# A change to a kernel

A Trainium2 kernel in raw Bass. Each change is traced through the code before it is run; then its result is given, and at the end why.

## The inputs

From the reference program:

~~~python
D_MODEL = 2048
BATCH = 1
SEQ = 1024
DEPTH = 1
CHUNK = 64
HEAD_DIM = 64
N_HEADS = 16
N_KV_HEADS = 2
GROUP = N_HEADS // N_KV_HEADS
ATTN_WIDTH = N_HEADS * HEAD_DIM
KV_WIDTH = N_KV_HEADS * HEAD_DIM
WINDOW = 128
WINDOW_CHUNKS = WINDOW // CHUNK
BAND = WINDOW_CHUNKS * CHUNK
N_BUCKETS = 32
MAX_DISTANCE = 128
CONV_WIDTH = D_MODEL // 2
CONV_K = 3
D_MIX = ATTN_WIDTH + CONV_WIDTH
SPLIT_SIZES = (ATTN_WIDTH, KV_WIDTH, KV_WIDTH, ATTN_WIDTH,
               CONV_WIDTH, CONV_WIDTH, CONV_WIDTH, CONV_WIDTH)
SPLIT_POINTS = tuple(int(s) for s in np.cumsum(SPLIT_SIZES)[:-1])
IN_COLS = int(sum(SPLIT_SIZES))
EPS = 1e-6
NEG = -1e30
kernel_name = "hymba_swa_sink_shortconv_t5bias"
_drawn_inputs = setup_inputs
def setup_inputs(seed: int = 0) -> dict:
    key = jax.random.key(seed)
    ks = jax.random.split(key, 9)
    f32 = jnp.float32
    x = jax.random.normal(ks[0], (BATCH, SEQ, D_MODEL), f32)
    norm_w = 1.0 + 0.02 * jax.random.normal(ks[1], (DEPTH, D_MODEL), f32)
    w_in = jax.random.normal(ks[2], (DEPTH, D_MODEL, IN_COLS), f32) * D_MODEL ** -0.5
    sinks = jax.random.normal(ks[3], (DEPTH, N_HEADS), f32)
    conv_w = jax.random.normal(ks[4], (DEPTH, CONV_K, CONV_WIDTH), f32) * CONV_K ** -0.5
    conv_b = 0.01 * jax.random.normal(ks[5], (DEPTH, CONV_WIDTH), f32)
    w_out = jax.random.normal(ks[6], (DEPTH, D_MIX, D_MODEL), f32) * D_MIX ** -0.5
    rel_bias = 0.5 * jax.random.normal(ks[7], (N_BUCKETS, N_HEADS), f32)
    final_norm_w = 1.0 + 0.02 * jax.random.normal(ks[8], (D_MODEL,), f32)
    return {"x": x, "norm_w": norm_w, "w_in": w_in, "sinks": sinks,
            "conv_w": conv_w, "conv_b": conv_b, "w_out": w_out,
            "rel_bias": rel_bias, "final_norm_w": final_norm_w}
def setup_inputs(seed=0):
    import zlib
    import numpy as np
    out = dict(_drawn_inputs(seed))
    spreads = {}
    factors = {'norm_w': 3.449, 'sinks': 64.0, 'conv_b': 61.587, 'final_norm_w': 8.186, 'rel_bias': 5.706}
    for name, (base, spread) in spreads.items():
        noise = np.random.default_rng([zlib.crc32(name.encode()), seed]).standard_normal(out[name].shape)
        drawn = base * np.exp(spread * noise) if base else spread * noise
        out[name] = __import__('jax').numpy.asarray(drawn.astype(out[name].dtype))
    for name, factor in factors.items():
        out[name] = (out[name] * factor).astype(out[name].dtype)
    return out
~~~

## The kernel

This version passes the check below. Parts that the changes do not touch are left out, as marked.

~~~python
import math
from contextlib import ExitStack
import numpy as np
import concourse.bass as bass
from concourse import mybir
F32 = mybir.dt.float32
F32R = mybir.dt.float32r
ALU = mybir.AluOpType
ACT = mybir.ActivationFunctionType
AX_X = mybir.AxisListType.X
P = 128
D = 2048
S = 1024
CHUNK = 64
HEAD = 64
# ... lines 16 to 21 left out
TAPS = 3
BUCKETS = 32
MAX_DISTANCE = 128
EPS = 1e-6
NEG = -1e30
SCALE = 1.0 / math.sqrt(HEAD)
REL = 192
LB = BAND + 1
N = 512
ST = S // P
KT = D // P
HK = KT // 2
QP = HK // 2
UNITS = S // CHUNK * KVH
GROUPS = CONV // P
# ... lines 37 to 41 left out
GATES, QKV, CONV0, OUT0, OUT1 = 0, 1, 2, 6, 7
BLOCKS = 8
ORDER = [(2, 1, 3, 6, 7, 5, 4)] + [(2, 1, 6, 7, 5, 3, 4)] * 5 + [(1, 2, 3, 6, 7, 5, 4), (2, 1, 6, 7, 5, 3, 4)]
AT = [{p: i for i, p in enumerate(o)} for o in ORDER]
ON_CHIP = (GATES, OUT0)
W_HOME = {1: (0, 0), 2: (0, 1), 3: (0, 1), 6: (0, 0), 7: (0, 0), 5: (1, 0), 4: (1, 1)}
X_HOME = {1: (0, 0), 2: (0, 1), 3: (1, 1), 6: (1, 1), 7: (0, 0), 5: (1, 0), 4: (1, 1)}
WIDE = (4, 5, 4, 4, 4, 4, 4, 4)
LEN = 7 * QP
STEPS = BLOCKS * LEN
# ... lines 52 to 57 stand in the diff
QKV_PARTS = (2, 3, 5, 6)
QKV_STORES = (4, 7, 11, 14)
UNIT0 = CONV0 * LEN + 5
UNIT = 12
def at(b, p, q=0):
    return b * LEN + AT[b][p] * QP + q
def place(n):
    return n // LEN, ORDER[n // LEN][n % LEN // QP], n % QP
def copy_count(b, p, t):
    return sum(3 * w for w in WIDE[:b]) + COPIED[b].index(p) * WIDE[b] + t + 1
def sum_count(b, p, t):
    return sum(4 * w for w in WIDE[:b]) + ADDED[b].index(p) * WIDE[b] + t + 1
def tiles_done(b, p, t):
    return sum(7 * (w - 1) for w in WIDE[:b]) + AT[b][p] * (WIDE[b] - 1) + t + 1
BANK, BANK_BEFORE = {}, {}
def _banks():
    held, free, loose = {}, [0, 1, 2, 3, 4, 5], []
    for b in range(BLOCKS):
# ... lines 76 to 81 left out
        for p in ORDER[b]:
# ... lines 83 to 87 left out
            goes_on = {6: 1, 7: 6}.get(p)
            if p == 3 and b not in ON_CHIP:
                goes_on = 5
            mine = []
            for t in range(WIDE[b]):
                if goes_on:
                    k = BANK[b, goes_on, t]
# ... lines 95 to 100 left out
                BANK[b, p, t] = k
                BANK_BEFORE[b, p, t] = held.get(k)
                held[k] = (b, p, t)
                mine.append(k)
            free += loose
            loose = []
            if not (p in (1, 6) or (p == 5 and b not in ON_CHIP)):
                loose = mine
_banks()
def is_parted(n):
    return n < QP
X_PLACE, X_BEFORE, X_TURN, S_TURN = {}, {}, {}, {}
def x_pair(n):
    return (n + 2) % 4
def _slots():
    holder, loads, stores = {}, {}, {}
    for n in range(STEPS):
        b = n // LEN
# ... lines 119 to 175 left out
def t5_one_hot():
    rel = np.arange(REL) - (BAND - 1)
    n = -rel
    half = BUCKETS // 2
# ... lines 180 to 188 left out
def build(nc, x, norm_w, w_in, sinks, conv_w, conv_b, w_out, rel_bias, final_norm_w, one_hot, out):
    ctx = ExitStack()
    with ctx:
        def sem(name):
            return ctx.enter_context(nc.semaphore(name))
# ... lines 194 to 207 left out
        X = 184 * KB
        x_main = sb("x_main", [P, XH, 2, N], X, F32R)
        x_far = [sb(f"x_far{i}", [P, 2, 2, N], Z + (48 + 8 * i) * KB, F32R) for i in range(2)]
        M = 204 * KB
        ident = sb("ident", [P, P], M)
        cols = sb("cols", [P, (TAPS + 1) * GROUPS + KT], M + 512)
        small = sb("small", [P, 128], M + 704)
        ssq = sb("ssq", [P, ST, 4], M + 1216)
        scratch = sb("scratch", [P, N], M + 1344)
# ... lines 217 to 251 left out
        y_back = [raw[:, 1, 0:HK, :].rearrange("p (t a) c -> p t (a c)", t=4),
                  z[:, 1, 0:HK, :].rearrange("p (t a) c -> p t (a c)", t=4)]
        final_row = raw[:, 0, 0:4, :].rearrange("p a c -> p (a c)")
# ... lines 255 to 263 left out
        y_ssq = small[:, 40:48]
        y_var = small[:, 48:56]
        y_rstd = small[:, 56:64]
        sink_row = small[:, 64:80]
        banks = ctx.enter_context(nc.psum_tensor("banks", [P, 8, N], F32))
# ... lines 269 to 307 left out
        step_done = sem("step_done")
        tile_done = sem("tile_done")
        copy_ready = sem("copy_ready")
        sum_ready = sem("sum_ready")
# ... lines 312 to 354 left out
        y_squared = sem("y_squared")
# ... lines 356 to 358 left out
        y_weighted = sem("y_weighted")
        y_var_ready = sem("y_var_ready")
        y_rstd_ready = sem("y_rstd_ready")
        y_final = sem("y_final")
        y_final_act = sem("y_final_act")
        out_stored = sem("out_stored")
# ... lines 365 to 368 left out
        out_v = out[0].rearrange("(t p) d -> p t d", p=P)
# ... lines 370 to 391 left out
        def wait_raw(engine, b, c, q):
            parts = sum(2 if CONV0 <= i < OUT0 else 1 for i in range(b + 1))
# ... lines 394 to 401 left out
        def _(sp):
# ... lines 403 to 429 left out
            def load_x(n):
                b, p, q = place(n)
                made = GATES if b < OUT0 else OUT0
# ... lines 433 to 485 left out
            def load_qk(u):
# ... lines 487 to 489 left out
                for c in range(2):
                    half = slice(c * HEAD, (c + 1) * HEAD)
# ... lines 492 to 532 left out
            def load_back(h):
                for i in ((1, 2) if h else (0, 3)):
                    sp.wait_ge(y_stored[i], 16)
                if h == 0:
                    sp.wait_ge(w_lo_ready, at(OUT1, 5, QP - 1) + 1)
                sp.dma_start(y_back[h], y_v[:, 4 * h:4 * h + 4, :]).then_inc(y_back_loaded[h], 16)
            def load_final_row():
                sp.wait_ge(w_lo_ready, at(OUT1, 7, 1) + 1)
                sp.dma_start(final_row, bass.AP(tensor=final_norm_w.tensor, offset=0, ap=[[0, P], [1, D]])
                             ).then_inc(final_row_loaded, 16)
            def store_out_1(t):
                sp.wait_ge(y_final, t + 1)
                sp.dma_start(out_v[:, 4 + t, 3 * N:], e[:, 1, t, :]).then_inc(out_stored, 16)
                sp.dma_start(out_v[:, 4 + t, 2 * N:3 * N], e[:, 2, t, :]).then_inc(out_stored, 16)
            def store_out_0(t):
                sp.wait_ge(y_final, 4 + 2 * t + 1)
                sp.dma_start(out_v[:, t, 3 * N:], e[:, 3, t, :]).then_inc(out_stored, 16)
                sp.wait_ge(y_final, 4 + 2 * t + 2)
                sp.dma_start(out_v[:, t, 2 * N:3 * N], e[:, 0, t, :]).then_inc(out_stored, 16)
# ... lines 552 to 586 left out
            for n in range(-3, STEPS):
# ... lines 588 to 593 left out
                for quarter in range(4):
# ... lines 595 to 660 left out
                    elif b == OUT1:
# ... lines 662 to 678 left out
                if n + 2 < STEPS:
                    b, p, q = place(n + 2)
                    if b + 1 < BLOCKS:
                        if p == 3:
                            load_raw(b + 1, 0, QP + q)
                        elif p == 7:
                            load_raw(b + 1, 0, q)
                        elif p == 5:
                            load_raw(b + 1, 1, q)
                        elif p == 4:
# ... lines 689 to 697 stand in the diff
            pool.memset(minus_half, -0.5).then_inc(constants_made, 1)
            pool.wait_ge(constants_made, 1)
            pool.affine_select(out=ident[:, :], in_=ident[:, :], compare_op=ALU.not_equal, fill=1.0, base=0,
                               pattern=[[-1, P]], channel_multiplier=1).then_inc(constants_made, 1)
            pool.wait_ge(constants_made, 2)
            def x_inv_std(tiles, turn):
                pool.wait_ge(x_squared, 7 + 2 * turn)
                pool.wait_ge(cols_ready, 4)
                pool.tensor_tensor(x_var[:, tiles], x_ssq[:, tiles], x_ssq_lo[:, tiles], ALU.add).then_inc(x_var_ready, 1)
                pool.wait_ge(x_var_ready, 2 * turn + 1)
                pool.tensor_scalar(x_var[:, tiles], x_var[:, tiles], 1.0 / D, EPS, ALU.mult, ALU.add
# ... lines 709 to 728 left out
            def more_s1():
                pool.wait_ge(more_loaded[2], 16)
                pool.wait_ge(more_loaded[3], 16)
                pool.tensor_tensor(a21, a21, a22, ALU.add).then_inc(more_s_ready, 1)
            def more_s2():
                pool.wait_ge(more_lo_ready, AT[QKV][1] + 1)
                pool.wait_ge(more_s_ready, 1)
                pool.tensor_tensor(a11, a21, a11, ALU.subtract).then_inc(more_s_ready, 1)
            def more_s4():
                pool.wait_ge(more_lo_ready, AT[QKV][2] + 1)
                pool.wait_ge(more_s_ready, 2)
                pool.tensor_tensor(a12, a12, a11, ALU.subtract).then_inc(more_s_ready, 1)
            def more_s3():
                pool.wait_ge(more_lo_ready, AT[QKV][6] + 1)
                pool.wait_ge(more_s_ready, 3)
                pool.tensor_tensor(a11, a22, a11, ALU.subtract).then_inc(more_s_ready, 1)
            def store_y(i, c, h):
                p = (ORDER[OUT0][1], 5, 5, 4)[i]
                pool.wait_ge(y_begun, 16 * ST)
                pool.wait_ge(sum_ready, sum_count(OUT0, p, 3))
                pool.dma_start(y_v[:, 4 * h:4 * h + 4, c * N:(c + 1) * N], e[:, i, :, :], accum_op=ALU.add
# ... lines 750 to 756 stand in the diff
            for n in range(-2, STEPS):
                for quarter in range(4):
                    if (n, quarter) in VAR_AT:
                        t = VAR_AT[n, quarter]
                        x_inv_std(slice(t, t + 1), TILES1.index(t) + 1)
                    for l in X_LO_AT.get((n, quarter), ()):
# ... lines 763 to 769 left out
                b, p, q = place(n + 2) if n + 2 < STEPS else (BLOCKS, 0, 0)
# ... lines 771 to 780 left out
                for l in (2 * n + 3, 2 * n + 4):
                    if l < 2 * STEPS and l // (2 * LEN) == OUT0:
                        store_x(pool, l // 2, l % 2)
                if n == at(OUT0, 3):
                    store_y(0, 0, 0)
                if n == OUT1 * LEN + 1:
                    pool.wait_ge(step_done, n)
                    store_y(1, 1, 1)
                if n == OUT1 * LEN + 3:
                    pool.wait_ge(step_done, n)
                    store_y(2, 0, 1)
                if n == OUT1 * LEN + 5:
                    pool.wait_ge(step_done, n)
                    store_y(3, 1, 0)
            for i in range(ST):
                y_inv_std(i)
        @block.scalar
        def _(act):
            def w_hi(n):
# ... lines 800 to 811 left out
                if n >= NW:
                    act.wait_ge(step_done, n - NW + 1)
                k = h * HK + 2 * q
                act.activation(w_ring[:, n % NW, :, 0, :], raw[:, c, k:k + 2, :], ACT.Copy).then_inc(w_hi_ready, 1)
            def x_hi(n, i):
# ... lines 817 to 819 left out
                made = 0 if b == GATES else 1
# ... lines 821 to 827 left out
                elif p == 6:
                    act.wait_ge(t2_ready, QP * made + q + 1)
                elif p == 7:
                    act.wait_ge(t3_ready, QP * made + q + 1)
                elif p == 5:
                    act.wait_ge(t1_ready, t1_count(b, q))
                else:
                    act.wait_ge(t4_ready, QP * made + q + 1)
                for was, j in X_BEFORE[n, i]:
                    act.wait_ge(step_done, was + 1)
                    if was // LEN in ON_CHIP and not is_parted(was):
                        act.wait_ge(x_stored[was // LEN == OUT0][S_TURN[was, j][0]], S_TURN[was, j][1])
                act.activation(x_halves(n)[i][:, 0, :], z[:, h, kt16, :], ACT.Copy).then_inc(x_hi_ready, 1)
            def square_x0(c, t):
# ... lines 842 to 846 left out
                act.activation(square, x_cols[c][:, t, :], ACT.Square,
                               accum_out=(x_ssq if c else x_ssq_lo)[:, t:t + 1]).then_inc(x_squared, 1)
            def square_x(t):
                i = TILES1.index(t)
                act.wait_ge(x_part_loaded[(1, 2, 0, 5)[t - 4]], 32 if t == 7 else 48)
                for c in range(2):
                    act.wait_ge(x_squared, 7 + 2 * i + c)
                    act.activation(square, x_tile[t][c], ACT.Square,
                                   accum_out=(x_ssq if c else x_ssq_lo)[:, t:t + 1]).then_inc(x_squared, 1)
            def scale_x_lo(t):
                act.wait_ge(x_rstd_ready, 1 + TILES1.index(t) + 1)
                act.activation(x_tile[t][0], x_tile[t][0], ACT.Copy, scale=x_rstd[:, t:t + 1]).then_inc(x_scaled_lo, 1)
            def scale_x_hi(t):
                act.wait_ge(x_rstd_ready, 1 + TILES1.index(t) + 1)
                act.activation(x_tile[t][1], x_tile[t][1], ACT.Copy, scale=x_rstd[:, t:t + 1]).then_inc(x_scaled_hi, 1)
# ... lines 862 to 866 left out
            def park_hi(j):
# ... lines 868 to 873 left out
                act.wait_ge(x_lo_ready, x_index(at(GATES, 5, j // 2), j % 2) + 1)
                act.activation(z[:, 1, j, :].bitcast(F32R), z[:, 0, HK + j, :], ACT.Copy).then_inc(park_hi_ready, 1)
            def copy_out(b, p, t):
# ... lines 877 to 910 left out
                if t < WIDE[b] - 1:
                    act.wait_ge(tile_done, tiles_done(b, p, t))
                else:
                    act.wait_ge(step_done, at(b, p, QP - 1) + 1)
                act.activation(e_tile(b, to, t), banks[:, BANK[b, p, t], :], ACT.Copy).then_inc(copy_ready, 1)
            def tanh_gate(i, half):
                to = (1, 0, 0, 0)[i]
                p = (ORDER[GATES][1], 5, 5, 4)[i]
                act.wait_ge(sum_ready, sum_count(GATES, p, 3))
# ... lines 920 to 945 left out
            def qkv_hi(i):
# ... lines 947 to 953 left out
                if QKV_KEYS[i]:
                    act.activation(stage_more[:, :].bitcast(F32R), e_more[:, i, :], ACT.Copy).then_inc(qkv_hi_ready, 1)
            def exp_logits(u):
# ... lines 957 to 959 left out
                for j in range(PAIRS):
                    op = act.activation(probs[:, j, :], logits[u % 2][:, j, :], ACT.Exp, bias=row_min[:, j:j + 1],
                                        scale=-1.0, accum_out=row_sum[:, j:j + 1])
# ... lines 963 to 967 left out
            def turn_p(u):
                act.wait_ge(probs_turned, u + 1)
                act.activation(pt_hi[:, :], pt_ps, ACT.Copy).then_inc(pt_hi_ready, 1)
# ... lines 971 to 976 left out
            def tanh_conv(b, h):
                if h:
                    act.wait_ge(sum_ready, sum_count(b, 5, 3))
                    act.wait_ge(conv_step, conv_count(b, 1))
                    act.activation(e[:, 0, 0:2, :], e[:, 1, 2:4, :], ACT.Tanh, scale=0.5).then_inc(conv_tanh, 1)
                else:
                    act.wait_ge(sum_ready, sum_count(b, 4, 3))
                    act.wait_ge(conv_step, conv_count(b, 8))
                    act.activation(e[:, 2, 0:2, :], e[:, 3, 2:4, :], ACT.Tanh, scale=0.5).then_inc(conv_tanh, 1)
            def square_y(r, i, t):
                c, h = ((0, 0), (1, 1), (0, 1), (1, 0))[i]
                if i < 2:
                    act.wait_ge(resid_added[i], t // 2 + 1)
                elif i == 2:
                    act.wait_ge(sum_ready, sum_count(OUT1, 3, t))
                else:
                    act.wait_ge(sum_ready, sum_count(OUT1, 4, t))
                if r > 0:
                    act.wait_ge(y_squared, r)
                act.activation(scratch[:, :], e[:, i, t, :], ACT.Square, accum_out=ssq[:, 4 * h + t, c:c + 1]
                               ).then_inc(y_squared, 1)
            def square_back(r, h, t):
                act.wait_ge(y_back_loaded[h], 16)
                act.wait_ge(y_squared, r)
                act.activation(square_dump, y_back[h][:, t, :], ACT.Square, accum_out=ssq[:, 4 * h + t, 2:3]
                               ).then_inc(y_squared, 1)
            def scale_back(h, t):
                act.wait_ge(y_rstd_ready, 4 * (1 - h) + t + 1)
                act.wait_ge(y_weighted, (4 if h else 8) + t + 1)
                act.activation(y_back[h][:, t, :], y_back[h][:, t, :], ACT.Copy, scale=y_rstd[:, 4 * h + t:4 * h + t + 1]
                               ).then_inc(y_final_act, 1)
            def store_back(h, t):
                act.wait_ge(y_final_act, 4 * (1 - h) + t + 1)
                act.dma_start(out_v[:, 4 * h + t, 0:2 * N], y_back[h][:, t, :]).then_inc(out_stored, 16)
# ... lines 1011 to 1023 left out
            for n in range(STEPS):
                b, p, q = place(n)
                i = AT[b][p]
                for quarter in range(4):
# ... lines 1028 to 1098 left out
                    if b == OUT1:
                        if i == 2 and q == 3:
                            square_y(quarter, 0, quarter)
# ... lines 1102 to 1105 left out
                        if (i, q) == (5, 2):
                            square_y(12 + quarter, 1, quarter)
                        if (i, q) == (5, 3) and quarter >= 2:
                            square_y(14 + quarter, 2, quarter - 2)
                        if (i, q) == (6, 0) and quarter in (1, 2):
                            square_y(17 + quarter, 2, quarter + 1)
                        if (i, q) == (6, 1) and quarter < 2:
                            scale_back(1, quarter)
                        if (i, q) == (6, 2) and quarter < 2:
                            scale_back(1, 2 + quarter)
# ... lines 1116 to 1125 stand in the diff
                b, p, q = place(n)
                c, h = W_HOME[p]
                k = h * HK + 2 * q
                dve.wait_ge(w_hi_ready, n + 1)
                dve.tensor_tensor(w_ring[:, n % NW, :, 1, :], raw[:, c, k:k + 2, :], w_ring[:, n % NW, :, 0, :],
                                  ALU.subtract).then_inc(w_lo_ready, 1)
            def x_lo(n, i):
                b, p, q = place(n)
                h, k = X_HOME[p]
                half = x_halves(n)[i]
                dve.wait_ge(x_hi_ready, x_index(n, i) + 1)
                dve.tensor_tensor(half[:, 1, :], z[:, h, k * HK + 2 * q + i, :], half[:, 0, :], ALU.subtract
                                  ).then_inc(x_lo_ready, 1)
            def place_0(k):
                i = ORDER0.index(k)
                dve.wait_ge(x0_turned, i + 1)
                if k >= HK:
                    dve.tensor_scalar(z[:, 0, k, :], banks[:, BANK0[k], :], norm_col[:, k:k + 1], None, ALU.mult
                                      ).then_inc(x0_placed, 1)
                else:
                    dve.wait_ge(factors_ready, 1)
                    dve.scalar_tensor_tensor(out=z[:, 0, k, :], in0=banks[:, BANK0[k], :], scalar=norm_col[:, k:k + 1],
                                             in1=factor_row, op0=ALU.mult, op1=ALU.mult).then_inc(x0_placed, 1)
            def square_last_low():
                for i in (3, 4):
                    dve.wait_ge(x_part_loaded[i], 16)
                dve.tensor_tensor(squares, x_cols[0][:, 3, :], x_cols[0][:, 3, :], ALU.mult).then_inc(cols_ready, 1)
                dve.wait_ge(cols_ready, 3)
                dve.tensor_reduce(x_ssq_lo[:, 3:4], squares, AX_X, ALU.add).then_inc(cols_ready, 1)
            def take_p2(t):
                dve.wait_ge(factors_ready, 1)
                if t < 3:
                    dve.wait_ge(tile_done, tiles_done(GATES, 2, t))
                else:
                    dve.wait_ge(step_done, at(GATES, 2, QP - 1) + 1)
# ... lines 1161 to 1163 left out
                dve.tensor_tensor(e[:, 0, t, :], banks[:, BANK[GATES, 2, t], :], factor_row, ALU.mult
                                  ).then_inc(copy_ready, 1)
            def t1_from_turn(k):
                dve.wait_ge(x1_turned, k + 1 if k < 4 else HK)
                dve.wait_ge(x0_placed, KT)
                dve.scalar_tensor_tensor(out=z[:, 1, k, :], in0=banks[:, BANK1[k % 4], :], scalar=norm_col[:, k:k + 1],
                                         in1=z[:, 0, k, :], op0=ALU.mult, op1=ALU.subtract).then_inc(t1_ready, 1)
# ... lines 1171 to 1176 left out
            def park_lo(j):
                dve.wait_ge(park_hi_ready, j + 1)
                if j < STAGED:
                    dve.tensor_tensor(park_stage[j][:, 1, :].bitcast(F32R), z[:, 0, HK + j, :], park_stage[j][:, 0, :],
                                      ALU.subtract).then_inc(park_lo_ready, 1)
# ... lines 1182 to 1185 left out
            def s1(b, q):
# ... lines 1187 to 1189 left out
                dve.tensor_tensor(raw[:, 1, k, :], raw[:, 1, k, :], raw[:, 1, high, :], ALU.add).then_inc(s1_ready, 1)
            def s2(b, q):
                k = slice(2 * q, 2 * q + 2)
                dve.wait_ge(w_lo_ready, at(b, 1, q) + 1)
                dve.wait_ge(s1_ready, QP * b + q + 1)
                dve.tensor_tensor(raw[:, 0, k, :], raw[:, 1, k, :], raw[:, 0, k, :], ALU.subtract).then_inc(s2_ready, 1)
            def s4(b, q):
                k, high = slice(2 * q, 2 * q + 2), slice(HK + 2 * q, HK + 2 * q + 2)
                dve.wait_ge(w_lo_ready, at(b, 2, q) + 1)
                dve.wait_ge(s2_ready, QP * b + q + 1)
                dve.tensor_tensor(raw[:, 0, high, :], raw[:, 0, high, :], raw[:, 0, k, :], ALU.subtract).then_inc(s4_ready, 1)
            def s3(b, q):
                k, high = slice(2 * q, 2 * q + 2), slice(HK + 2 * q, HK + 2 * q + 2)
                dve.wait_ge(w_lo_ready, at(b, 6, q) + 1)
                dve.wait_ge(s4_ready, QP * b + q + 1)
                dve.tensor_tensor(raw[:, 0, k, :], raw[:, 1, high, :], raw[:, 0, k, :], ALU.subtract).then_inc(s3_ready, 1)
            def t1(b, q):
                k = slice(2 * q, 2 * q + 2)
                dve.wait_ge(mix_loaded[q], 16)
                dve.wait_ge(mix_loaded[8 + q], 16)
                dve.tensor_tensor(z[:, 1, k, :], z[:, 1, k, :], z[:, 0, k, :], ALU.subtract).then_inc(t1_ready, 1)
            def t2(b, q):
                k, high = slice(2 * q, 2 * q + 2), slice(HK + 2 * q, HK + 2 * q + 2)
                dve.wait_ge(x_lo_ready, x_index(at(b, 3, q), 1) + 1)
                dve.wait_ge(t1_ready, t1_count(b, q))
                dve.tensor_tensor(z[:, 1, high, :], z[:, 1, high, :], z[:, 1, k, :], ALU.subtract).then_inc(t2_ready, 1)
            def t3(b, q):
                k, high = slice(2 * q, 2 * q + 2), slice(HK + 2 * q, HK + 2 * q + 2)
                dve.wait_ge(x_lo_ready, x_index(at(b, 1, q), 1) + 1)
                dve.wait_ge(t2_ready, (QP if b == OUT0 else 0) + q + 1)
                dve.tensor_tensor(z[:, 0, k, :], z[:, 1, high, :], z[:, 0, k, :], ALU.subtract).then_inc(t3_ready, 1)
            def t4(b, q):
                high = slice(HK + 2 * q, HK + 2 * q + 2)
                dve.wait_ge(x_lo_ready, x_index(at(b, 6, q), 1) + 1)
# ... lines 1224 to 1226 left out
                dve.tensor_tensor(z[:, 1, high, :], z[:, 1, high, :], z[:, 0, high, :], ALU.subtract).then_inc(t4_ready, 1)
            def sums(b, p, t):
                if t == 0 and p == 5:
                    if b == QKV:
                        dve.wait_ge(gate_stored[1], 16)
                    elif b == CONV0:
                        dve.wait_ge(qkv_stored, 16 * QKV_STORES[1])
                    elif CONV0 < b <= OUT0:
# ... lines 1235 to 1243 stand in the diff
                ps = banks[:, BANK[b, p, t], :]
                e0, e1, e2, e3 = (e_tile(b, i, t) for i in range(4))
                if p in (1, 2):
                    dve.wait_ge(copy_ready, copy_count(b, ORDER[b][0], t))
                    dve.tensor_tensor(e0, e0, ps, ALU.add).then_inc(sum_ready, 1)
                elif p == 6:
                    dve.wait_ge(copy_ready, copy_count(b, 3, t))
                    dve.tensor_tensor(e2, e2, ps, ALU.add).then_inc(sum_ready, 1)
                elif p == 5 and b in ON_CHIP:
                    dve.wait_ge(copy_ready, copy_count(b, 7, t))
                    dve.tensor_tensor(e1, e3, ps, ALU.add)
                    dve.wait_ge(sum_ready, sum_count(b, 6, t))
                    dve.tensor_tensor(e2, e2, ps, ALU.add).then_inc(sum_ready, 1)
                elif p == 5:
                    dve.wait_ge(copy_ready, copy_count(b, 7, t))
                    dve.tensor_tensor(e1, e3, ps, ALU.add).then_inc(sum_ready, 1)
                elif p == 3:
                    dve.wait_ge(copy_ready, copy_count(b, 6, t))
                    if b == OUT1:
                        dve.wait_ge(resid_added[2], t // 2 + 1)
                    dve.tensor_tensor(e2, e2, ps, ALU.add).then_inc(sum_ready, 1)
                else:
                    dve.wait_ge(sum_ready, sum_count(b, 5, t))
                    if b == OUT1:
                        dve.wait_ge(resid_added[3], 2)
                    dve.tensor_tensor(e3, e3, ps, ALU.subtract).then_inc(sum_ready, 1)
            def silu_gate(i, half):
                at_tanh = (1, 0, 0, 0)[i]
                pair = slice(2 * half, 2 * half + 2)
                dve.wait_ge(gate_tanh, 2 * i + half + 1)
                dve.scalar_tensor_tensor(out=e[:, i, pair, :], in0=e[:, at_tanh, pair, :], scalar=1.0,
                                         in1=e[:, i, pair, :], op0=ALU.add, op1=ALU.mult).then_inc(gate_ready, 1)
            def more_lo(p):
# ... lines 1277 to 1279 left out
                dve.tensor_tensor(xw[:, i % 2, 1, :, :], x_raw[:, c, h * HK:(h + 1) * HK, :], xw[:, i % 2, 0, :, :],
                                  ALU.subtract).then_inc(more_lo_ready, 1)
# ... lines 1282 to 1288 left out
            def relative_table():
                dve.wait_ge(step_done, LEN)
# ... lines 1291 to 1293 left out
                dve.tensor_scalar(rel_tab, banks[0:HEADS, 6, 0:REL], -1.0, None, ALU.mult).then_inc(rel_copied, 1)
            def attention_setup():
                dve.wait_ge(qkv_stored, 16 * QKV_STORES[3])
                dve.wait_ge(step_done, CONV0 * LEN)
# ... lines 1298 to 1300 left out
                for kv in range(KVH):
                    for par in range(2):
                        rows = slice(par * CHUNK, (par + 1) * CHUNK)
                        sink = sink_row[rows, :].rearrange("p (v j a) -> p v j a", v=KVH, a=2)[:, kv, :, par]
                        dve.tensor_scalar(logits[kv][rows, :, BAND], sink, -1.0, None, ALU.mult).then_inc(edges_written, 1)
                dve.memset(u_buf[:, :, 0:2], 0.0).then_inc(edges_written, 1)
            def shift_logits(u):
# ... lines 1308 to 1314 left out
                dve.scalar_tensor_tensor(out=logits[kv][:, :, lo:BAND], in0=logit_ps[:, :, 1, lo:],
                                         scalar=-SCALE, in1=bias[:, kv * PAIRS:(kv + 1) * PAIRS, lo:],
                                         op0=ALU.mult, op1=ALU.add).then_inc(logits_read, 1)
                dve.wait_ge(logits_read, u * 2 + 1)
                dve.scalar_tensor_tensor(out=logits[kv][:, :, lo:BAND], in0=logit_ps[:, :, 0, lo:],
                                         scalar=-SCALE, in1=logits[kv][:, :, lo:BAND],
                                         op0=ALU.mult, op1=ALU.add).then_inc(logits_read, 1)
# ... lines 1322 to 1326 left out
                dve.tensor_reduce(row_min, logits[kv][:, :, :], AX_X, ALU.min).then_inc(min_ready, 1)
# ... lines 1328 to 1334 left out
            def turn_v_lo(chunk):
                dve.wait_ge(v_hi_ready, chunk + 1)
                dve.tensor_tensor(v_cur[:, :, 1, :], v_ps[:, 0:P].rearrange("p (h d) -> p h d", h=KVH), v_cur[:, :, 0, :],
                                  ALU.subtract).then_inc(v_ready, 1)
            def turn_p_lo(u):
                dve.wait_ge(pt_hi_ready, u + 1)
                dve.tensor_tensor(pt_lo[:, :], pt_ps, pt_hi[:, :], ALU.subtract).then_inc(pt_lo_ready, 1)
            def gate_output(u):
# ... lines 1343 to 1351 left out
                dve.scalar_tensor_tensor(out=o_mix[:, :, :], in0=o_mix[:, :, :], scalar=0.5, in1=g_cur[:, :, :],
                                         op0=ALU.mult, op1=ALU.mult).then_inc(o_ready, 1)
            def conv_u(b, h):
# ... lines 1355 to 1357 left out
                dve.wait_ge(sum_ready, sum_count(b, 3 if h else 1, 3))
                dve.tensor_tensor(u_buf[:, :, 2 + h * N:2 + (h + 1) * N], e[:, src, 2:4, :], e[:, src, 0:2, :], ALU.mult
                                  ).then_inc(conv_step, 1)
            def conv_taps(b, h, taps_now):
                first = 9 if h else 2
                for tap in taps_now:
                    for g in range(2):
                        i = first + 2 * (2 - tap) + g
                        dve.wait_ge(conv_step, conv_count(b, first - 1 if tap == 2 else i - 2))
# ... lines 1367 to 1369 left out
                        if tap == 2:
                            dve.tensor_scalar(y, u, taps[:, 2, col:col + 1], taps[:, 3, col:col + 1],
                                              ALU.mult, ALU.add).then_inc(conv_step, 1)
                        else:
                            dve.scalar_tensor_tensor(out=y, in0=u, scalar=taps[:, tap, col:col + 1], in1=y,
                                                     op0=ALU.mult, op1=ALU.add).then_inc(conv_step, 1)
            def conv_mix(b, h):
# ... lines 1377 to 1383 left out
                dve.scalar_tensor_tensor(out=mix, in0=y_buf[:, :, h * N:(h + 1) * N], scalar=0.5, in1=mix,
                                         op0=ALU.mult, op1=ALU.mult).then_inc(conv_step, 1)
                dve.wait_ge(conv_step, conv_count(b, i + 1))
                dve.tensor_tensor(mix, mix, gate, ALU.mult).then_inc(conv_step, 1)
            def add_resid(i, half):
                pair = slice(2 * half, 2 * half + 2)
                dve.wait_ge(resid_loaded[i], 16)
                if i == 2:
                    dve.wait_ge(copy_ready, copy_count(OUT1, 6, 2 * half + 1))
                else:
                    dve.wait_ge(sum_ready, sum_count(OUT1, (ORDER[OUT1][1], 5, 3, 5)[i], 2 * half + 1))
                dve.tensor_tensor(e[:, i, pair, :], e[:, i, pair, :], resid[i][:, pair, :], ALU.add
                                  ).then_inc(resid_added[i], 1)
            def weight_y(t):
                dve.wait_ge(final_row_loaded, 16)
                dve.wait_ge(y_squared, 4)
                dve.tensor_tensor(e[:, 0, t, :], e[:, 0, t, :], final_row[:, 2 * N:3 * N], ALU.mult
                                  ).then_inc(y_weighted, 1)
            def weight_back(h, t):
                dve.wait_ge(final_row_loaded, 16)
                dve.wait_ge(y_squared, (4 if h else 8) + t + 1)
                dve.tensor_tensor(y_back[h][:, t, :], y_back[h][:, t, :], final_row[:, 0:2 * N], ALU.mult
                                  ).then_inc(y_weighted, 1)
            def y_variance(i):
                tile = (4 + i) % 8
                dve.wait_ge(y_squared, 17 + i)
                dve.tensor_reduce(y_ssq[:, tile:tile + 1], ssq[:, tile, 0:3], AX_X, ALU.add).then_inc(y_var_ready, 1)
                dve.wait_ge(y_var_ready, 2 * i + 1)
                dve.tensor_scalar(y_var[:, tile:tile + 1], y_ssq[:, tile:tile + 1], 1.0 / D, EPS, ALU.mult, ALU.add
                                  ).then_inc(y_var_ready, 1)
            def finish_1(t):
                rstd = y_rstd[:, 4 + t:5 + t]
                dve.wait_ge(y_rstd_ready, t + 1)
                dve.scalar_tensor_tensor(out=e[:, 1, t, :], in0=e[:, 1, t, :], scalar=rstd,
                                         in1=final_row[:, 3 * N:], op0=ALU.mult, op1=ALU.mult)
                dve.scalar_tensor_tensor(out=e[:, 2, t, :], in0=e[:, 2, t, :], scalar=rstd,
                                         in1=final_row[:, 2 * N:3 * N], op0=ALU.mult, op1=ALU.mult).then_inc(y_final, 1)
            def finish_0(t):
                rstd = y_rstd[:, t:t + 1]
                dve.wait_ge(y_rstd_ready, 4 + t + 1)
# ... lines 1424 to 1429 stand in the diff
            place_0(8)
            place_0(9)
            w_lo(0)
            x_lo(0, 0)
            x_lo(0, 1)
            dve.wait_ge(rows_turned, 2)
            dve.tensor_copy(cols[:, 0:(TAPS + 1) * GROUPS], banks[:, 7, KT:KT + (TAPS + 1) * GROUPS]).then_inc(cols_ready, 1)
# ... lines 1437 to 1441 left out
            for n in range(STEPS):
                b, p, q = place(n)
                i = AT[b][p]
                for quarter in range(4):
                    if q == QP - 1 and quarter > 0 and p in ADDED[b] and not (b == OUT1 and p == 4):
                        sums(b, p, quarter - 1)
                    if quarter == 0 and n > 0 and q == 0:
                        was_b, was_p, _ = place(n - 1)
                        if was_p in ADDED[was_b]:
                            for t in range(3, WIDE[was_b]):
                                sums(was_b, was_p, t)
                    if (n, quarter) == FACTORS_AT:
                        dve.wait_ge(factors_turned, 1)
                        dve.tensor_copy(factor_row, banks[:, FACTOR_BANK, :]).then_inc(factors_ready, 1)
# ... lines 1456 to 1466 left out
                    if quarter == 0:
                        l = 2 * n + 3
                        if X_TABLED <= l < 2 * STEPS and l // (2 * LEN) in ON_CHIP:
# ... lines 1470 to 1569 left out
                    if b == OUT1:
# ... lines 1571 to 1588 left out
                        if (i, q, quarter) == (6, 0, 1):
                            y_variance(0)
                            y_variance(1)
                        if (i, q, quarter) == (6, 0, 3):
                            finish_1(0)
                            finish_1(1)
                        if (i, q, quarter) == (6, 1, 0):
                            y_variance(2)
# ... lines 1597 to 1606 stand in the diff
                i = ORDER0.index(k)
                part = 3 + k // 4 if k < HK else min((k - HK) // 2, 2)
                pe.wait_ge(x_part_loaded[part], 16)
                bank = BANK0[k]
                had = [j for j in ORDER0[:i] if BANK0[j] == bank]
                if k == 11:
# ... lines 1613 to 1617 left out
                for t in range(4):
                    op = pe.transpose(banks[:, bank, t * P:(t + 1) * P], x_cols[k // HK][:, t, k % HK * P:(k % HK + 1) * P],
                                      ident[:, :])
                op.then_inc(x0_turned, 1)
            def turn_rows():
# ... lines 1623 to 1625 left out
                pe.transpose(banks[:, 7, KT:KT + rows], setup_rows[0:rows, :], ident[0:rows, 0:rows]).then_inc(rows_turned, 1)
            def turn_factors():
                pe.wait_ge(x_rstd_ready, 1)
                pe.wait_ge(x0_placed, HK)
                for t in range(4):
                    op = pe.matmul(banks[:, FACTOR_BANK, t * P:(t + 1) * P], x_rstd[:, t:t + 1].to_broadcast([P, P]),
                                   ident[:, :], start=True, stop=True)
                op.then_inc(factors_turned, 1)
            def turn_x1(k):
                bank = BANK1[k % 4]
# ... lines 1636 to 1643 left out
                elif bank < 4:
                    pe.wait_ge(copy_ready, copy_count(GATES, 2, bank))
                else:
                    pe.wait_ge(x0_placed, KT - (7 - bank))
                for t in range(4, 8):
                    op = pe.transpose(banks[:, bank, (t - 4) * P:(t - 3) * P], x_tile[t][k // HK][:, k % HK * P:(k % HK + 1) * P],
                                      ident[:, :])
                op.then_inc(x1_turned, 1)
            def wait_bank(b, p, t):
# ... lines 1653 to 1656 left out
                if was is None:
# ... lines 1658 to 1660 left out
                    pe.wait_ge(copy_ready, copy_count(*was))
                else:
                    pe.wait_ge(sum_ready, sum_count(*was))
                if b == OUT0 and p in (1, 2):
                    pe.wait_ge(o_summed, UNITS)
                    pe.wait_ge(pt_lo_ready, UNITS)
# ... lines 1667 to 1687 stand in the diff
                pe.wait_ge(w_lo_ready, n + 1)
                if b in ON_CHIP:
                    pe.wait_ge(x_lo_ready, x_index(n, 1) + 1)
                else:
                    pe.wait_ge(x_loaded[x_pair(n)], X_TURN[n])
                if b == QKV and q == 0:
                    pe.wait_ge(more_lo_ready, AT[b][p] + 1)
            def queries_by_keys(u):
                pe.wait_ge(qk_loaded, u * 64 + 64)
                if u == 0:
                    pe.wait_ge(rel_copied, 2)
                    pe.wait_ge(sum_ready, sum_count(QKV, 4, 4))
# ... lines 1700 to 1716 left out
            def probs_by_values(u):
# ... lines 1718 to 1722 left out
                pe.matmul(banks[:, 5, :], v_pair, pt_hi[:, :], start=True, stop=False)
                pe.matmul(banks[:, 5, :], v_pair, pt_lo[:, :], start=False, stop=True).then_inc(pv_done, 1)
            def extras(n, quarter):
# ... lines 1726 to 1731 left out
                if (n, quarter) == (QKV * LEN + 6, 0):
                    pe.wait_ge(rel_loaded, 48)
                    pe.wait_ge(sum_ready, sum_count(GATES, 4, 3))
                    pe.matmul(banks[0:HEADS, 6, 0:REL], rel_rows, hot_rows, start=True, stop=True
# ... lines 1736 to 1747 left out
            first = (TAPS + 1) * GROUPS
            pe.transpose(banks[:, 7, 0:KT], setup_rows[first:, :], ident[first:first + KT, first:first + KT]
# ... lines 1750 to 1756 left out
            for t in range(4):
                product(GATES, 2, 0, t, 0, (0,))
# ... lines 1759 to 1762 left out
            for t in range(4):
                product(GATES, 2, 0, t, 0, (2,))
            pe.wait_ge(x_lo_ready, 1)
            for t in range(4):
                product(GATES, 2, 0, t, 0, (1,))
            for n in range(STEPS - TAIL):
                b, p, q = place(n)
                for t in range(WIDE[b]):
                    if t < 4:
                        extras(n, t)
                    if t == 0:
                        wait_operands(n)
                    if q == 0:
                        wait_bank(b, p, t)
                    for kt in ((2 * q, 2 * q + 1) if n > 0 else (1,)):
                        op = product(b, p, kt, t, n)
                    if q == QP - 1 and t < WIDE[b] - 1:
# ... lines 1780 to 1792 stand in the diff
    import concourse.bacc as _bacc
    from concourse import mybir as _mybir
    from concourse.bass_utils import run_bass_kernel_spmd as _run
    nc = _bacc.Bacc("TRN2", target_bir_lowering=False, num_devices=1)
    given = {name: _np.ascontiguousarray(inputs[name]) for name in _INS}
# ... lines 1798 to 1802 left out
    args.append(nc.dram_tensor("out_0_dram", (1, S, D), F32, kind="ExternalOutput").ap())
# ... lines 1804 to 1806 left out
~~~

## The check

Each version is built for the chip and then run in the instruction-level simulator with its race detector on. The run must end, and the outputs must be finite and agree with the reference within bounds. A version can fail by a data race, a semaphore race, a deadlock, NaN or inf, wrong values, a read of memory that it has not written, or a refusal by the build. The simulator fills memory that was never written with NaN and refuses most reads of bytes that still belong to an earlier tile. The race detector takes semaphore waits and drains, with what follows from them, as order. Queue order serves between TensorE's matmuls and transposes, except in the row-tile case below; on another engine it does not order a compute instruction's write after an earlier compute instruction's read, whatever the distance. It also counts as data races, when nothing orders them, two engines on one PSUM bank and 32-partition quadrant, reads included; two matmuls from different row tiles of one tiling mode into one bank and quadrant; and two Pool instructions in which different Q7 cores both read or both write the same 16 partitions, the cores being counted from each operand's start partition. A wait on an engine's compute instruction covers its earlier compute instructions. Most reads of SBUF or PSUM bytes last written under another tensor's name are refused, padding included.

## Change 1, to the kernel above

~~~diff
--- before.py
+++ after.py
@@ -52,6 +52,7 @@
 NW = 3
 XH = 5
 TAIL = 3
+HALVES = (slice(0, N // 2), slice(N // 2, N))
 COPIED = [(o[0], 3, 7) if b in ON_CHIP else (o[0], 6, 7) for b, o in enumerate(ORDER)]
 ADDED = [(o[1], 6, 5, 4) if b in ON_CHIP else (o[1], 5, 3, 4) for b, o in enumerate(ORDER)]
 QKV_KEYS = (True, False, True, False)
@@ -689,9 +690,15 @@
                             load_raw(b + 1, 1, QP + q)
             for t in range(4):
                 store_out_1(t)
-            for t in range(4):
+            for t in range(3):
                 store_out_0(t)
-            sp.wait_ge(out_stored, 16 * 3 * ST)
+            sp.wait_ge(y_final, 4 + 7)
+            sp.dma_start(out_v[:, 3, 2 * N:3 * N], e[:, 0, 3, :]).then_inc(out_stored, 16)
+            sp.wait_ge(y_final_act, 8)
+            sp.dma_start(out_v[:, 3, 0:N], y_back[0][:, 3, 0:N]).then_inc(out_stored, 16)
+            sp.wait_ge(y_final, 4 + 8)
+            sp.dma_start(out_v[:, 3, 3 * N:], e[:, 3, 3, :]).then_inc(out_stored, 16)
+            sp.wait_ge(out_stored, 16 * (3 * ST + 1))
         @block.gpsimd
         def _(pool):
             pool.memset(ident[:, :], 0.0).then_inc(constants_made, 1)
@@ -750,7 +757,7 @@
                                ).then_inc(y_stored[i], 16)
             def y_inv_std(i):
                 tile = (4 + i) % 8
-                pool.wait_ge(y_var_ready, 2 * i + 2)
+                pool.wait_ge(y_var_ready, (2 * i + 2, 7 + i, 15)[(i > 3) + (i > 6)])
                 pool.tensor_tensor(y_rstd[:, tile:tile + 1], y_var[:, tile:tile + 1], minus_half[:, 0:1], ALU.pow
                                    ).then_inc(y_rstd_ready, 1)
             x_inv_std(slice(0, 4), 0)
@@ -1116,10 +1123,25 @@
                         if (i, q) == (6, 2) and quarter >= 2:
                             store_back(1, 2 * quarter - 4)
                             store_back(1, 2 * quarter - 3)
-            for t in range(4):
-                square_y(20 + t, 3, t)
+            def square_last(r, t, c, at):
+                act.wait_ge(sum_ready, sum_count(OUT1, 4, t) + (1 if at == 1 and t == 3 else 0))
+                act.wait_ge(y_squared, r)
+                act.activation(scratch[:, c], e[:, 3, t, c], ACT.Square, scale=1.0 / math.sqrt(D),
+                               accum_out=ssq[:, t, at:at + 1]).then_inc(y_squared, 1)
+            for t in range(3):
+                square_last(20 + t, t, slice(0, N), 1)
+                if t == 2:
+                    square_last(23, 3, HALVES[0], 3)
                 scale_back(0, t)
                 store_back(0, t)
+            square_last(24, 3, HALVES[1], 1)
+            act.wait_ge(y_rstd_ready, 8)
+            act.wait_ge(y_weighted, 12)
+            for c in range(2):
+                act.activation(y_back[0][:, 3, c * N:(c + 1) * N], y_back[0][:, 3, c * N:(c + 1) * N], ACT.Copy,
+                               scale=y_rstd[:, 3:4]).then_inc(y_final_act, 1)
+            act.wait_ge(y_final_act, 9)
+            act.dma_start(out_v[:, 3, N:2 * N], y_back[0][:, 3, N:2 * N]).then_inc(out_stored, 16)
         @block.vector
         def _(dve):
             def w_lo(n):
@@ -1235,9 +1257,7 @@
                         dve.wait_ge(conv_stored[1], 16 * (b - CONV0))
                     elif b == OUT1:
                         dve.wait_ge(y_stored[1], 16)
-                if b == OUT1 and p == 4 and t == 3:
-                    dve.wait_ge(step_done, STEPS - TAIL + 1)
-                elif t < WIDE[b] - 1:
+                if t < WIDE[b] - 1:
                     dve.wait_ge(tile_done, tiles_done(b, p, t))
                 else:
                     dve.wait_ge(step_done, at(b, p, QP - 1) + 1)
@@ -1424,6 +1444,12 @@
                 dve.scalar_tensor_tensor(out=e[:, 3, t, :], in0=e[:, 3, t, :], scalar=rstd,
                                          in1=final_row[:, 3 * N:], op0=ALU.mult, op1=ALU.mult).then_inc(y_final, 1)
                 dve.tensor_scalar(e[:, 0, t, :], e[:, 0, t, :], rstd, None, ALU.mult).then_inc(y_final, 1)
+            def finish_last():
+                rstd = y_rstd[:, 3:4]
+                dve.wait_ge(y_rstd_ready, 8)
+                dve.tensor_scalar(e[:, 0, 3, :], e[:, 0, 3, :], rstd, None, ALU.mult).then_inc(y_final, 1)
+                dve.scalar_tensor_tensor(out=e[:, 3, 3, :], in0=e[:, 3, 3, :], scalar=rstd,
+                                         in1=final_row[:, 3 * N:], op0=ALU.mult, op1=ALU.mult).then_inc(y_final, 1)
             dve.wait_ge(rows_turned, 1)
             dve.tensor_copy(norm_col, banks[:, 7, 0:KT]).then_inc(cols_ready, 1)
             dve.wait_ge(cols_ready, 1)
@@ -1597,10 +1623,33 @@
                             y_variance(3)
                         if (i, q) == (6, 1) and quarter >= 2:
                             finish_1(quarter)
-            for t in range(4):
+            def last_sum(half):
+                if half:
+                    dve.wait_ge(step_done, STEPS - TAIL + 1)
+                else:
+                    dve.wait_ge(tile_done, tiles_done(OUT1, 4, 2) + 1)
+                    dve.wait_ge(sum_ready, sum_count(OUT1, 5, 3))
+                c = HALVES[half]
+                dve.tensor_tensor(e[:, 3, 3, c], e[:, 3, 3, c], banks[:, BANK[OUT1, 4, 3], c], ALU.subtract
+                                  ).then_inc(sum_ready, 1)
+            dve.wait_ge(y_squared, 12)
+            dve.tensor_reduce(y_ssq[:, 0:4], ssq[:, 0:4, 0:3:2], AX_X, ALU.add).then_inc(y_var_ready, 1)
+            dve.wait_ge(y_var_ready, 9)
+            dve.tensor_scalar(y_var[:, 0:4], y_ssq[:, 0:4], 1.0 / D, EPS, ALU.mult, ALU.add).then_inc(y_var_ready, 1)
+            def last_variance(t, at, squared, made):
+                dve.wait_ge(y_squared, squared)
+                dve.wait_ge(y_var_ready, made)
+                dve.tensor_tensor(y_var[:, t:t + 1], y_var[:, t:t + 1], ssq[:, t, at:at + 1], ALU.add).then_inc(y_var_ready, 1)
+            for t in range(3):
                 sums(OUT1, 4, t)
-                y_variance(4 + t)
+                last_variance(t, 1, 21 + t, 10 + t)
+                if t == 2:
+                    last_sum(0)
                 finish_0(t)
+            last_variance(3, 3, 24, 13)
+            last_sum(1)
+            last_variance(3, 1, 25, 14)
+            finish_last()
         @block.tensor
         def _(pe):
             def turn_x0(k):
@@ -1667,21 +1716,21 @@
             def warm(count):
                 for _ in range(count):
                     pe.matmul(banks[:, BANK[GATES, 2, 0], 0:P], ident[:, :], ident[:, :], start=True, stop=True)
-            def product(b, p, kt, t, n, parts=(0, 1, 2)):
-                bank = banks[:, BANK[b, p, t], :]
+            def product(b, p, kt, t, n, parts=(0, 1, 2), cols=slice(0, N)):
+                bank = banks[:, BANK[b, p, t], cols]
                 w, a = w_ring[:, n % NW, kt % 2, :, :], x_halves(n)[kt % 2]
                 goes_on = p in (6, 7) or (p == 3 and b not in ON_CHIP)
                 first = kt == 0 and not goes_on
                 for i in parts:
                     wi, xi = ((0, 0), (0, 1), (1, 0))[i]
                     if b >= OUT0:
-                        left, right = a[:, xi, t * P:(t + 1) * P], w[:, wi, :]
+                        left, right = a[:, xi, t * P:(t + 1) * P], w[:, wi, cols]
                     elif t < 4:
                         left, right = w[:, wi, t * P:(t + 1) * P], a[:, xi, :]
                     else:
                         left, right = xw[:, AT[b][p] % 2, wi, kt, :], a[:, xi, :]
-                    op = pe.matmul(bank, left, right, start=(first and i == 0), stop=(kt == HK - 1 and i == 2),
-                                   skip_group_check=goes_on)
+                    op = pe.matmul(bank, left, right, start=(first and i == 0), stop=(kt == (1 if (b, p, t) == (OUT1, 4, 3) else HK - 1) and i == 2),
+                                   skip_group_check=goes_on or cols.stop - cols.start < N)
                 return op
             def wait_operands(n):
                 b, p, q = place(n)
@@ -1780,13 +1829,14 @@
                         op.then_inc(tile_done, 1)
                 op.then_inc(step_done, 1)
             for t in range(4):
-                for n in range(STEPS - TAIL, STEPS):
-                    q = place(n)[2]
-                    if t == 0:
-                        wait_operands(n)
-                    for kt in (2 * q, 2 * q + 1):
-                        op = product(OUT1, 4, kt, t, n)
-                op.then_inc(tile_done if t < 3 else step_done, 1)
+                for half in range(2 if t == 3 else 1):
+                    for n in range(STEPS - TAIL, STEPS):
+                        q = place(n)[2]
+                        if t == 0:
+                            wait_operands(n)
+                        for kt in (2 * q, 2 * q + 1):
+                            op = product(OUT1, 4, kt, t, n, cols=HALVES[half] if t == 3 else slice(0, N))
+                    op.then_inc(step_done if half else tile_done, 1)
 _INS = ["x", "norm_w", "w_in", "sinks", "conv_w", "conv_b", "w_out", "rel_bias", "final_norm_w"]
 def kernel(**inputs):
     import numpy as _np
~~~

### Trace

1. The diff, hunk by hunk.
 - Constants: `HALVES` is columns 0:256 and 256:512.
 - SP: tile 3's final stores are split, and the total wait becomes `16 * (3 * ST + 1)`.
 - Pool: `y_inv_std` gets a new wait table on `y_var_ready`.
 - ACT: `square_last` writes `ssq` columns 1 and 3. Tile 3's scaling is split in two, with one ACT-issued store.
 - DVE `sums`: the special wait for (OUT1, 4, 3) is removed.
 - DVE: `finish_last`, `last_sum`, `last_variance` and a batched partial variance are added, on `e`, `y_var`, `y_ssq` and `banks[:, BANK[OUT1, 4, 3], c]`.
 - PE: `product` gains `cols` and a different `stop`. The tail runs tile 3 in two halves, incrementing `tile_done` and then `step_done`.

2. Stores. `store_out_1` gives 4 x 2 = 8, `store_out_0` for three tiles gives 6, and SP's three new ones make 17. ACT has four `store_back(1, ..)`, three `store_back(0, ..)` and one direct store, which is 8. The sum is 25 = 3 x 8 + 1, so the final wait is met only by all of them. The column ranges for tile 3 are 2N:3N, 0:N, 3N: and N:2N, which cover the row once.

3. `y_final`. `finish_1` leaves 4 and `finish_0` for t = 0..2 leaves 10. `finish_last` scales `e[:, 0, 3]` for 11 and then `e[:, 3, 3]` for 12. SP waits 11 before the first and 12 before the second, which agrees with the order. `y_final_act` is 4 after the h = 1 tiles and 7 after three h = 0 tiles. The first half then makes 8 and the second 9, so SP's 8 covers columns 0:N and ACT's 9 covers N:2N. The increments of each semaphore come from a single engine, so no other one can fill a count early.

4. `y_var_ready`. Four calls of `y_variance` leave 8. The batched reduce makes 9 and the scaling 10. Tiles 0, 1 and 2 make 11, 12 and 13, and tile 3 makes 14 and 15. The Pool table gives 2, 4, 6, 8 for i = 0..3. For i = 4, 5, 6 it gives 7 + i = 11, 12, 13, and for i = 7 it gives 15. Each matches. `last_variance` waits 10, 11, 12, 13 and 14 before its own additions, so each same-engine read after write has a semaphore.

5. `y_squared`. Twenty squares precede the end. `square_last` gives 21, 22, 23, then 24 (tile 3, half 0, column 3) and 25 (half 1, column 1). DVE waits 21 + t, 24 and 25. The batched reduce waits 12. `weight_back(0, t)` shows that the h = 0 back squares begin after 8, so 12 covers columns 0 and 2 of tiles 0..3. The slice `0:3:2` reads exactly those, so column 3 is not read unwritten. The scale `1.0 / math.sqrt(D)` makes each new square sum already divided by D, which agrees with a base of partial sum times 1/D plus EPS.

6. Is there a cycle? DVE order is sums(2), last_variance(2), last_sum(0), finish_0(2), last_variance(3, 3), last_sum(1). ACT order is square 22, square 23 (which needs last_sum(0)), scale_back(0, 2), square 24 (which needs last_sum(1)). `finish_0(2)` needs only Pool's i = 6 at 13, already made by last_variance(2). last_variance(3, 3) needs count 24, whose input comes from last_sum(0), earlier on DVE. The PE tail waits on nothing from these. The chain advances.

7. The removed special wait in `sums` belonged to t = 3 of (OUT1, 4). The end loop now calls `sums` only for t = 0..2, whose waits are on `tile_done`. Its replacement is in `last_sum(1)`: `dve.wait_ge(step_done, STEPS - TAIL + 1)`. The main loop gives STEPS - TAIL and the second half gives one more, so that wait means all of tile 3 is complete. `sum_ready` rises twice for tile 3, and `square_last` adds 1 for the second.

8. PE groups. The tail steps are q = 1, 2, 3, thus kt = 2..7. The main loop's q = 0 step does kt = 0, 1 for tile 3 at full width, with `start` at kt 0, i 0 and `stop` at kt 1, i 2. The halves then run 3 x 2 x 3 = 18 matmuls each with start False and the group check skipped. The written bits of all 512 columns were set by the first step, so both halves accumulate. Output width 256 agrees with `w[:, wi, cols]`. Values are not disturbed.

9. Which memory do the two halves occupy? `banks` is `[P, 8, N]` in F32 with N = 512, so one index is 2048 bytes, one full PSUM bank. `bank = banks[:, BANK[b, p, t], cols]` keeps the same index for both halves: bytes 0..1023 and 1024..2047 of one bank, on all 128 partitions and so all four quadrants.

10. May DVE read that bank while PE writes it? PE order for t = 3 is 18 matmuls into columns 0:256, `op.then_inc(step_done if half else tile_done, 1)` on `tile_done`, then 18 matmuls into columns 256:512 with no wait between. `wait_operands` is called only at t = 0. DVE's `last_sum(0)` waits `tile_done` at `tiles_done(OUT1, 4, 2) + 1`, exactly the increment after half 0, and `sum_ready` for (OUT1, 5, 3), an older event. It then reads `banks[:, BANK[OUT1, 4, 3], 0:256]`. The disjoint columns do not help: the Trainium skill's PSUM page says any two engines on the same bank and 32-partition quadrant collide whatever the address, and asks for guarding by bank and quadrant.

11. Can some other chain order half 1 against this read? For the read to come first, PE would have to wait before half 1 on `sum_ready` or on something that follows it, and its tail contains no such wait. For the read to come second, DVE would have to wait on `step_done` at STEPS - TAIL + 1, but that wait stands only in `last_sum(1)`, issued after `last_sum(0)`. DVE's wait on half 0 covers earlier matmuls, not the later 18. The old code read this bank only after the `step_done` increment, so it had no such overlap.

12. Other tail reads: `sums(OUT1, 4, 2)` reads the bank of tile 2 while PE works on tile 3. Those are separate indices within one product's tile list, so this pair is not affected.

13. Weighing. The counters, values and stores agree with themselves. The one fault is the pair of `last_sum(0)` reading and PE half 1 writing the same bank and quadrants with no ordering on any schedule. The forecast is a data race reported on that PSUM bank near the end of the run, ahead of any value comparison.

Verdict before the run: it fails with a data race (chance of passing: 4 in 100).

### Result

The version failed with a data race.

~~~text
PsumBankConflict: PSUM bank conflict (core 0): DVE READ(banks) and the earlier PE WRITE(banks) both use PSUM bank 1, partitions 0-31, and nothing orders them: the earlier instruction is PE instruction #6040 and engine DVE is only synchronized with PE instructions through #6022.
Prior Instruction I-13809 :  PE Matmult out=[dt.float32@banks_set+768:[[4096, 128], [1, 256]]] in=[dt.float32r@w_ring_52_set+3840:[[6144, 128], [1, 256]], dt.float32r@x_main_53_set+3456:[[5120, 128], [1, 128]]] start_tensor_calc=False stop_tensor_calc=False tile_size=(128, 128) tile_position=(0, 0)  update:S[step_done]++1
Current Instruction I-6719 : DVE TensorTensor wait:S[sum_ready]>=124 out=[dt.float32@e_50_set+7680:[[8192, 128], [1, 256]]] in=[dt.float32@e_50_set+7680:[[8192, 128], [1, 256]], dt.float32@banks_set+512:[[4096, 128], [1, 256]]] op=AluOpType.subtract  update:S[sum_ready]++1
~~~

## Trying a fix

Steps 10 and 11 found it. `PE instruction #6040` ends half 1, 18 matmuls after `#6022`, the half-0 increment that DVE waits on; offsets 768 and 512 are both in bank 1. Half 1 needs another bank, since a later wait would cancel the overlap.

~~~diff
--- before.py
+++ after.py
@@ -109,4 +109,5 @@
                 loose = mine
 _banks()
+SPARE = next(k for k in range(6) if k not in [BANK[OUT1, 4, t] for t in range(4)])
 def is_parted(n):
     return n < QP
@@ -1627,9 +1628,10 @@
                 if half:
                     dve.wait_ge(step_done, STEPS - TAIL + 1)
+                    dve.wait_ge(sum_ready, sum_count(OUT1, 4, 3))
                 else:
                     dve.wait_ge(tile_done, tiles_done(OUT1, 4, 2) + 1)
                     dve.wait_ge(sum_ready, sum_count(OUT1, 5, 3))
-                c = HALVES[half]
-                dve.tensor_tensor(e[:, 3, 3, c], e[:, 3, 3, c], banks[:, BANK[OUT1, 4, 3], c], ALU.subtract
+                c, bank = (HALVES[1], SPARE) if half else (slice(0, N), BANK[OUT1, 4, 3])
+                dve.tensor_tensor(e[:, 3, 3, c], e[:, 3, 3, c], banks[:, bank, c], ALU.subtract
                                   ).then_inc(sum_ready, 1)
             dve.wait_ge(y_squared, 12)
@@ -1718,8 +1720,9 @@
                     pe.matmul(banks[:, BANK[GATES, 2, 0], 0:P], ident[:, :], ident[:, :], start=True, stop=True)
             def product(b, p, kt, t, n, parts=(0, 1, 2), cols=slice(0, N)):
-                bank = banks[:, BANK[b, p, t], cols]
+                apart = cols.start > 0
+                bank = banks[:, SPARE if apart else BANK[b, p, t], cols]
                 w, a = w_ring[:, n % NW, kt % 2, :, :], x_halves(n)[kt % 2]
                 goes_on = p in (6, 7) or (p == 3 and b not in ON_CHIP)
-                first = kt == 0 and not goes_on
+                first = (kt == 0 and not goes_on) or (apart and kt == 2)
                 for i in parts:
                     wi, xi = ((0, 0), (0, 1), (1, 0))[i]
@@ -1730,6 +1733,7 @@
                     else:
                         left, right = xw[:, AT[b][p] % 2, wi, kt, :], a[:, xi, :]
-                    op = pe.matmul(bank, left, right, start=(first and i == 0), stop=(kt == (1 if (b, p, t) == (OUT1, 4, 3) else HK - 1) and i == 2),
-                                   skip_group_check=goes_on or cols.stop - cols.start < N)
+                    op = pe.matmul(bank, left, right, start=(first and i == 0),
+                                   stop=(kt == (1 if (b, p, t) == (OUT1, 4, 3) and not apart else HK - 1) and i == 2),
+                                   skip_group_check=goes_on or cols.stop < N)
                 return op
             def wait_operands(n):
@@ -1831,4 +1835,6 @@
             for t in range(4):
                 for half in range(2 if t == 3 else 1):
+                    if half:
+                        pe.wait_ge(sum_ready, sum_count(OUT1, 3, 3))
                     for n in range(STEPS - TAIL, STEPS):
                         q = place(n)[2]
~~~

Half 1 starts a fresh group at kt 2 in `SPARE`, whose earlier readers the `sum_ready` wait covers. `last_sum(0)` subtracts all of bank 1, including kt 0 and 1 of the right columns; `last_sum(1)` subtracts the rest after waiting for that write. Increment counts stay the same. The remaining risk is a left-out use of the spare bank, or a fault that the stopped run had hidden; both seem small. Chance of passing: 86 in 100.

The patched version passed the check.

The run confirms that half 1 in `SPARE` removes the conflict and that the values hold; the patched version was not run on a chip. The patch cures the fault and keeps the early square of half 0. It gives up a second bank, and `last_sum(0)` now subtracts 512 columns in place of 256. Four tiles leave two of the six banks for `SPARE` to choose from, but that the chosen one has no unordered use late in the run rested on left-out lines; the passing run bears it out. No other printed place needs mending.

## Why change 1 failed

The deciding rule is collision by PSUM bank and 32-partition quadrant, not by address, and it comes from the Trainium skill's PSUM page. Before the change, the wait for `step_done` at `STEPS - TAIL + 1` stood ahead of the only read of tile 3's product in the last pass. A chip would be harmed: the page reports `PSUM_COLLISION`, status 1004 and wrong data for colliding readers, disjoint columns included, when accesses overlap in time.

The trace in hindsight. Steps 9 to 11 decided the case, and they hold. Step 5's "Twenty squares precede the end" rests partly on left-out calls, though the printed `square_y` arguments and the waits in `weight_back` fit it. Step 12's separate tile banks rest on the partly omitted `_banks`. The failing run settles only the bank pair.

The counters, scaled variance and split stores checked in steps 2 to 6 stand unchanged in the patched version, whose pass supports them. Step 7's `step_done` wait stands there too, joined by one on `sum_ready` for the columns that both calls of `last_sum` write. The failing version's own values past the conflict were not shown.

To carry over. When a PSUM tile is split by columns so that one half can be read early, check whether TensorE still writes the other half in the same bank and quadrant after the semaphore that releases the reader, with no wait that orders those writes after the read.
